# A change to a kernel

A Trainium2 kernel in raw Bass. Each change is traced through the code before it is run; then its result is given, and at the end why.

## The inputs

From the reference program:

~~~python
D_MODEL = 1024
BATCH = 1
SEQ = 4096
DEPTH = 1
CHUNK = 64
GLA_WIDTH = D_MODEL // 2
GLA_HEADS = 4
GLA_DV = GLA_WIDTH // GLA_HEADS
GLA_DK = GLA_DV // 2
GLA_KW = GLA_HEADS * GLA_DK
GLA_LOWRANK = 16
GLA_GATE_NORM = 16.0
HG_WIDTH = D_MODEL // 2
HG_EXPAND = 128
HG_HEADS = HG_WIDTH // HG_EXPAND
HG_DK = HG_EXPAND
HG_DV = HG_WIDTH // HG_HEADS
IN_WIDTHS = [GLA_KW, GLA_KW, GLA_WIDTH, GLA_WIDTH, GLA_LOWRANK,
             HG_WIDTH, HG_WIDTH, HG_WIDTH, HG_WIDTH, 2 * D_MODEL]
IN_TOTAL = int(sum(IN_WIDTHS))
IN_SPLITS = [int(s) for s in np.cumsum(IN_WIDTHS)[:-1]]
EPS = 1e-6
LB_FLOOR = 1e-30
kernel_name = "hybrid_gla_hgrn2_chunk_causal_adaln"
_drawn_inputs = setup_inputs
def setup_inputs(seed: int = 0) -> dict:
    key = jax.random.key(seed)
    ks = jax.random.split(key, 16)
    D = D_MODEL
    nrm = jax.random.normal
    f32 = jnp.float32
    return {
        "x": nrm(ks[0], (BATCH, SEQ, D), f32),
        "c": nrm(ks[1], (BATCH, D), f32),
        "norm_w": 1.0 + 0.02 * nrm(ks[2], (DEPTH, D), f32),
        "ada_w": nrm(ks[3], (DEPTH, D, 3 * D), f32) * D ** -0.5,
        "ada_b": 0.02 * nrm(ks[4], (DEPTH, 3 * D), f32),
        "w_in": nrm(ks[5], (DEPTH, D, IN_TOTAL), f32) * D ** -0.5,
        "gla_wa2": nrm(ks[6], (DEPTH, GLA_LOWRANK, GLA_KW), f32) * GLA_LOWRANK ** -0.5,
        "gla_ba": 0.1 * nrm(ks[7], (DEPTH, GLA_KW), f32),
        "gla_norm_w": 1.0 + 0.02 * nrm(ks[8], (DEPTH, GLA_DV), f32),
        "hgrn_gamma": nrm(ks[9], (DEPTH, HG_WIDTH), f32),
        "hgrn_norm_w": 1.0 + 0.02 * nrm(ks[10], (DEPTH, HG_DV), f32),
        "merge_b": 0.02 * nrm(ks[11], (DEPTH, 2 * D), f32),
        "w_up_gla": nrm(ks[12], (DEPTH, GLA_WIDTH, D), f32) * GLA_WIDTH ** -0.5,
        "w_up_hgrn": nrm(ks[13], (DEPTH, HG_WIDTH, D), f32) * HG_WIDTH ** -0.5,
        "w_out": nrm(ks[14], (DEPTH, D, D), f32) * D ** -0.5,
        "final_norm_w": 1.0 + 0.02 * nrm(ks[15], (D,), f32),
    }
def setup_inputs(seed=0):
    import zlib
    import numpy as np
    out = dict(_drawn_inputs(seed))
    spreads = {}
    factors = {'norm_w': 4.44,
     'gla_ba': 2.875,
     'gla_norm_w': 8.0,
     'hgrn_norm_w': 8.0,
     'merge_b': 8.0,
     'final_norm_w': 2.846}
    for name, (base, spread) in spreads.items():
        noise = np.random.default_rng([zlib.crc32(name.encode()), seed]).standard_normal(out[name].shape)
        drawn = base * np.exp(spread * noise) if base else spread * noise
        out[name] = __import__('jax').numpy.asarray(drawn.astype(out[name].dtype))
    for name, factor in factors.items():
        out[name] = (out[name] * factor).astype(out[name].dtype)
    return out
~~~

## The kernel

This version passes the check below. Parts that the changes do not touch are left out, as marked.

~~~python
import concourse.bass as bass
from concourse import mybir
from contextlib import ExitStack
P = 128
D = 1024
KT = D // P
T = 512
NT = T // P
CHUNK = 64
NC_BLK = T // CHUNK
LR = 16
GKW = 256
GW = GKW + LR
HEADS = 4
EPS = 1e-6
RAW, RING = 4, 3
SLOT_W = 4 * GW
F0, GK0, I0, GV0, GQ0, HQ0, GZ0, HZ0, MG0 = 0, 4, 6, 10, 14, 16, 20, 24, 28
# ... lines 19 to 24 left out
        UP_SLOT[_s] = _j - 1
        _s += 1
# ... lines 27 to 33 stand in the diff
OG_AT = [24, 24, 25, 26, 28, 28, 29, 29]
# ... lines 35 to 44 stand in the diff
    def __init__(self, sem, per, head=0):
        self.sem, self.per, self.head = sem, per, head
    def at(self, b, n):
        return b * self.per + (self.head + n)
def build(nc, x, xt, mod_in, cols, rows, w_stream, ada, out):
    fp32, f32r = mybir.dt.float32, mybir.dt.float32r
    ALU, ACT, AX = mybir.AluOpType, mybir.ActivationFunctionType, mybir.AxisListType
    NB = x.shape[0] // T
    ctx = ExitStack()
    with ctx:
        base = nc.sbuf_base
        top = [(base + 31) // 32 * 32]
        def sb(name, shape, dt, at=None):
            size = 4
            for n in shape[1:]:
                size *= n
            if at is None:
                at = top[0]
                top[0] = (at + size + 31) // 32 * 32
            return nc.alloc_sbuf_tensor_at(name, shape, dt, offset=at)
        def here():
            return top[0]
        def sem(name):
            return ctx.enter_context(nc.semaphore(name))
        def signal(name, per, head=0):
            return Signal(sem(name), per, head)
        h_at = here()
        h_hi = sb("h_hi", [P, KT, T], f32r)
        h_lo = sb("h_lo", [P, KT, T], f32r)
        w_raw = sb("w_raw", [P, RAW, SLOT_W], fp32)
        w_hi = sb("w_hi", [P, RING, SLOT_W], f32r)
        w_lo = sb("w_lo", [P, RING, SLOT_W], f32r)
        o_at = here()
        o_hi = sb("o_hi", [P, 2 * HEADS, T], f32r)
        o_lo = sb("o_lo", [P, 2 * HEADS, T], f32r)
        z_f = sb("z_f", [P, NT, 512], fp32, at=o_at)
# ... lines 81 to 89 left out
        m_hi = sb("m_hi", [P, KT, T], f32r)
        m_lo = sb("m_lo", [P, KT, T], f32r)
# ... lines 92 to 102 left out
        xn = sb("xn", [P, 2, D], fp32, at=q_at)
        xf = sb("xf", [P, 2, 2, T], fp32, at=q_at)
        q_g = sb("q_g", [P, 2, T], fp32)
# ... lines 106 to 111 stand in the diff
        a_cols = sb("a_cols", [P, 6, NC_BLK], fp32)
        gates_at = here()
        gates = sb("gates", [P, 2, 2, T], fp32)
# ... lines 115 to 122 left out
        gate_bc = sb("gate_bc", [P, D], fp32)
# ... lines 124 to 132 left out
        cT, norm_w, merge_b, nw = col[:, 0:8], col[:, 8:16], col[:, 16:32], col[:, 32:34]
# ... lines 134 to 136 left out
        small = sb("small", [P, 8], fp32)
# ... lines 138 to 145 left out
        y_ss = sb("y_ss", [P, NT], fp32)
        y_rs = sb("y_rs", [P, NT], fp32)
        assert top[0] <= nc.sbuf_usable_end, (top[0], nc.sbuf_usable_end)
        def bank(name):
            return ctx.enter_context(nc.psum_tensor(name, [P, 512], fp32))
# ... lines 151 to 160 stand in the diff
        a_done = signal("a_done", 24)
        f_copied = signal("f_copied", 4)
        gk_copied = signal("gk_copied", 4)
        i_copied = signal("i_copied", 4)
        gv_copied = signal("gv_copied", 4)
        z_sig = signal("z_sig", 8)
# ... lines 167 to 169 left out
        hq_used = signal("hq_used", 4)
        mg_used = signal("mg_used", 16, 16)
# ... lines 172 to 178 stand in the diff
        log_a_ready, la_hi_done, la_split = (signal("log_a_ready", 1), signal("la_hi_done", 1),
                                             signal("la_split", 1))
# ... lines 181 to 201 left out
        x_rstd = signal("x_rstd", 4)
        xf_in = [signal(f"xf_in{r}", 32, -32) for r in range(2)]
# ... lines 204 to 211 stand in the diff
        const_in, pool_link, consts = sem("const_in"), sem("pool_link"), sem("consts")
# ... lines 213 to 215 left out
        ada_in = [[sem(f"ada_in{n}{half}") for half in "ab"] for n in range(6)]
        ada_sum, ada_pe, mod_copied, modT, mod_col, c_ready, mod_ready = (
            sem("ada_sum"), sem("ada_pe"), sem("mod_copied"), sem("modT"), sem("mod_col"),
# ... lines 219 to 221 left out
        def wait_tile(eng, b, group, t, s):
            if t < 3:
                eng.wait_ge(a_done.sem, a_done.at(b, 3 * group + t + 1))
            else:
                eng.wait_ge(slot_done.sem, slot_done.at(b, s + 1))
        def pair(j, first):
            return gates[:, j - 2, :, :] if first and j >= 2 else xf[:, j % 2, :, :]
        block = ctx.enter_context(nc.Block())
# ... lines 230 to 238 stand in the diff
            def load_first_x(t):
                sp.dma_start(xy[:, t, :], x[t * P:(t + 1) * P, :]).then_inc(first_x_in[t], 16)
            def load_pair(nb, j, first=False):
                sp.dma_start(pair(j, first), xt[bass.ds(nb * P, P), j * 2 * T:(j + 1) * 2 * T]
                             .rearrange("p (k n) -> p k n", k=2)).then_inc(
                                 first_xf_in[j] if first else xf_in[j % 2].sem, 16)
# ... lines 245 to 273 left out
            for t in range(NT):
                sp.dma_start(wa2[32 * t:32 * t + LR, :], mod_in[:, :]).then_inc(const_in, 16)
            def body(b, last, first=False):
                for s in range(SLOTS):
                    if first and s == 0:
# ... lines 279 to 291 stand in the diff
                        for t in (2, 3):
                            sp.wait_ge(x_sq.sem, x_sq.at(b + 1, t - 1))
                            load_x(b + 1, t)
# ... lines 295 to 303 stand in the diff
            body(0, False, first=True)
            with sp.Fori(1, NB - 1) as b:
                body(b, False)
            body(NB - 1, True)
            sp.wait_ge(out_stored.sem, out_stored.at(NB, 0))
        @block.gpsimd
        def _(pool):
            links = [0]
            def link(ins):
                links[0] += 1
                ins.then_inc(pool_link, 1)
                pool.wait_ge(pool_link, links[0])
# ... lines 316 to 335 left out
            def inverse_root(dst, src, ready):
                k = dst.shape[1]
                nc.gpsimd.tensor_tensor(dst, src, eps_t[:, 0:k], ALU.add).then_inc(pool_pow, 1)
# ... lines 339 to 345 left out
            for t in range(NT):
# ... lines 347 to 367 stand in the diff
        def _(act):
            AF = nc.scalar.activation
            link_at = [None, 0, 0]
            def link(ins):
                link_at[1] += 1
                ins.then_inc(act_link, 1)
# ... lines 374 to 382 stand in the diff
                else:
# ... lines 384 to 388 left out
                nc.scalar.activation(small[:, 0:1], x_ss[:, t:t + 1], ACT.Copy).then_inc(x_sq.sem, 1)
            def h_high(nb, j, first=False):
                act.wait_ge(x_scaled.sem, x_scaled.at(nb, j + 1))
                for kk in range(2):
                    k = 2 * j + kk
                    last = AF(h_hi[:, k, :], pair(j, first)[:, kk, :], ACT.Identity, bias=s_col[:, k:k + 1])
                last.then_inc(h_hi_done.sem, 1)
# ... lines 396 to 417 left out
            def softplus_abs(buf, signals):
                link(AF(buf, buf, ACT.Abs))
# ... lines 420 to 432 stand in the diff
                            AF(lr[:, t, 0:LR], A[t][:, GKW:GW], ACT.Copy)
                            AF(gk[:, t, :], A[t][:, 0:GKW], ACT.Copy).then_inc(gk_copied.sem, 1)
                    if s == I0 + 3:
                        for t in range(NT):
                            wait_tile(act, b, 2, t, s)
                            AF(v_h[:, t, :], A[t][:, :], ACT.Copy).then_inc(i_copied.sem, 1)
                    if s == GV0 + 3:
                        for t in range(NT):
                            wait_tile(act, b, 3, t, s)
                            AF(v_g[:, t, :], A[t][:, :], ACT.Copy).then_inc(gv_copied.sem, 1)
                    for fam, at in ((0, GZ0 + 3), (1, HZ0 + 3)):
                        if s == at:
                            if fam:
                                act.wait_ge(og_ready.sem, og_ready.at(b, 4))
                            for t in range(NT):
                                if fam == 0:
# ... lines 449 to 460 stand in the diff
                        AF(q_g[:, n, :], F[n % 2][:, :], ACT.Copy, scale=0.125).then_inc(gq_used.sem, 1)
                    if HQ0 <= s < GZ0:
# ... lines 463 to 465 left out
                        AF(gates[:, 0, n % 2, :], F[n % 2][:, :], ACT.Sigmoid).then_inc(hq_sig.sem, 1)
                    if s in MG_SLOT:
                        j, g = MG_SLOT[s]
# ... lines 469 to 481 stand in the diff
                    if s == 5:
                        link(AF(flat(t1), flat(t1), ACT.Exp, scale=-1.0))
                        AF(flat(t1), flat(t1), ACT.Ln, bias=1.0).then_inc(f_act.sem, 1)
# ... lines 485 to 487 left out
                    if s == 10:
                        link(AF(flat(t1), flat(t1), ACT.Exp, scale=-1.0))
                        AF(flat(t1), flat(t1), ACT.Ln, bias=1.0).then_inc(f_act.sem, 1)
# ... lines 491 to 512 left out
                    if s == 16:
# ... lines 514 to 517 left out
                        for n in range(2):
                            AF(kexp[:, 2 * n:2 * n + 2, :].rearrange("p t n -> p (t n)"), R[n][:, :],
                               ACT.Exp, scale=keep[:, 0:1]).then_inc(kexp_g.sem, 1)
# ... lines 521 to 526 left out
                    for i in range(8):
                        if s == STEP_AT[i] + 1:
# ... lines 529 to 534 stand in the diff
                                for r in range(2):
                                    last_copy = AF(heads[:, :, r, :], F[r][:, 0:GKW].rearrange("p (q n) -> p q n", q=2),
                                                   ACT.Copy)
                                last_copy.then_inc(o_copied.sem, 1)
                            else:
                                AF(o_tm[:, t, 512:1024], O_BANK[i][:, :], ACT.Copy).then_inc(o_copied.sem, 1)
# ... lines 541 to 543 left out
                            AF(h_tmp[:, 0:4, :].rearrange("p a n -> p (a n)"),
                               o_tm[:, t, fam * 512:(fam + 1) * 512], ACT.Square,
                               scale=P ** -0.5).then_inc(o_sq.sem, 1)
                    for i in range(8):
                        if s == OT_AT[i]:
                            fam, t = divmod(i, 4)
                            act.wait_ge(oT_done.sem, oT_done.at(b, i + 1))
                            src = OT_BANK[i]
                            AF(o_hi[:, 4 * fam:4 * fam + 4, t * P:(t + 1) * P],
                               src[:, :].rearrange("p (a n) -> p a n", a=4), ACT.Copy,
                               scale=nw[:, fam:fam + 1]).then_inc(o_hi_done.sem, 1)
                    if not last:
                        for t in range(NT):
                            if s == XSQ_AT[t]:
# ... lines 558 to 565 stand in the diff
            body(NB - 1, True)
        @block.vector
        def _(dve):
            V = nc.vector
            link_at = [None, 0, 0]
            def link(ins):
                link_at[1] += 1
                ins.then_inc(dve_link, 1)
                dve.wait_ge(dve_link, link_at[0] * DVE_LINKS + (link_at[2] + link_at[1])
                            if link_at[0] is not None else link_at[1])
# ... lines 576 to 582 stand in the diff
                for t in range(NT):
                    last = V.tensor_scalar(h_tmp[:, t, :], ident[:, :], x_rs[:, t:t + 1], None, ALU.mult)
                last.then_inc(x_diag.sem, 1)
            def x_scale(nb, j, first=False):
                tiles = pair(j, first)
                dve.wait_ge(first_xf_in[j] if first else xf_in[j % 2].sem,
# ... lines 589 to 591 left out
                for kk in range(2):
                    k = 2 * j + kk
                    last = V.scalar_tensor_tensor(out=tiles[:, kk, :], in0=tiles[:, kk, :],
# ... lines 595 to 597 left out
            def h_low(nb, j, first=False):
                dve.wait_ge(h_hi_done.sem, h_hi_done.at(nb, j + 1))
                dve.wait_ge(x_scaled.sem, x_scaled.at(nb, j + 1))
                for kk in range(2):
                    k = 2 * j + kk
                    last = V.scalar_tensor_tensor(out=h_lo[:, k, :], in0=pair(j, first)[:, kk, :],
# ... lines 604 to 606 left out
            def ada_partial(n):
                w = ada_w[n]
                dve.wait_ge(ada_in[n][0], 16)
                for k in range(ADA_DVE[n]):
                    if k == 4:
                        dve.wait_ge(ada_in[n][1], 16)
                    if k == 0:
                        ins = V.tensor_scalar(w[:, 0, :], w[:, 0, :], c_act[:, 0:1], None, ALU.mult)
                    else:
                        ins = V.scalar_tensor_tensor(out=w[:, 0, :], in0=w[:, k, :], scalar=c_act[:, k:k + 1],
# ... lines 617 to 648 left out
            dve.wait_ge(mod_col, 4)
# ... lines 650 to 656 stand in the diff
            x_scale(0, 1, first=True)
            h_low(0, 1, first=True)
            for s in range(1, RING):
# ... lines 660 to 671 left out
            def gate_column(n):
# ... lines 673 to 675 left out
                cols_ = slice(n * 512, (n + 1) * 512)
                V.tensor_tensor(gate_bc[:, cols_], F[n][:, :], gate_bc[:, cols_], ALU.add).then_inc(mg_used.sem, 8)
            def over_tiles(row, n):
                return row.unsqueeze(1).broadcast_to([P, NT, n])
            def body(b, last, first=False):
                link_at[0], link_at[1] = b, 0
                for s in range(SLOTS):
                    if s in (GZ0 + 3, HZ0 + 3):
                        fam = (s - GZ0) // 4
                        for t in range(NT):
# ... lines 686 to 706 stand in the diff
                        dve.wait_ge(hq_sig.sem, hq_sig.at(b, n + 1))
                        V.scalar_tensor_tensor(out=q_h[:, n, :], in0=F[n % 2][:, :], scalar=float(P) ** -0.5,
                                               in1=gates[:, 0, n % 2, :], op0=ALU.mult,
                                               op1=ALU.mult).then_inc(hq_used.sem, 1)
                    if s in UP_SLOT:
                        j = UP_SLOT[s]
                        dve.wait_ge(mg_used.sem, mg_used.at(b, 2 * j + 2))
                        for g in range(2):
                            ins = V.tensor_tensor(gates[:, j % 2, g, :], gates[:, j % 2, g, :],
# ... lines 716 to 722 stand in the diff
                    if first and s in (1, 3):
                        gate_partial(s // 2)
                    if first and s in (5, 7):
# ... lines 726 to 733 stand in the diff
                                               op0=ALU.max, op1=ALU.add)
                        link(V.scalar_tensor_tensor(out=z_f[:, :, :], in0=z_f[:, :, :], scalar=0.0,
                                                    in1=t1[:, :, :], op0=ALU.min, op1=ALU.subtract))
                    if s == 7:
                        link(V.tensor_tensor(z_f[:, :, :], z_f[:, :, :], over_tiles(c2, 512), ALU.add))
                    if s == 8:
                        V.tensor_tensor(t1[:, :, :], z_f[:, :, :], over_tiles(c1, 512),
                                        ALU.subtract).then_inc(f_dve.sem, 1)
# ... lines 742 to 754 left out
                    if s == 9:
                        dve.wait_ge(y_done.sem, y_done.at(b, 1))
                        for t in range(NT):
                            ins = V.tensor_tensor(y_g[:, t, :], Y_BANK[t][:, 0:GKW], ba_bc, ALU.add)
# ... lines 759 to 784 left out
                    for i in range(8):
                        if s == STEP_AT[i]:
                            fam, t = divmod(i, 4)
                            dve.wait_ge(dS_done.sem, dS_done.at(b, i + 1))
                            for c in range(2):
                                n = 2 * t + c
                                for g in range(2 if fam == 0 else 4):
                                    if fam == 0:
                                        ins = V.scalar_tensor_tensor(
# ... lines 794 to 796 left out
                                    else:
                                        ins = V.scalar_tensor_tensor(
# ... lines 799 to 824 left out
                    for i in range(8):
                        if s == OT_AT[i]:
# ... lines 827 to 829 left out
                            V.scalar_tensor_tensor(
# ... lines 831 to 833 left out
                                in1=o_hi[:, 4 * fam:4 * fam + 4, frames].bitcast(fp32),
                                op0=ALU.mult, op1=ALU.subtract).then_inc(o_split.sem, 1)
                    if not last:
# ... lines 837 to 848 stand in the diff
                                                   op1=ALU.mult).then_inc(y_ready.sem, 1)
                assert last or link_at[1] == DVE_LINKS, f"DVE_LINKS {link_at[1]}"
            body(0, False, first=True)
# ... lines 852 to 855 left out
        def _(pe):
            mm, tr = nc.tensor.matmul, nc.tensor.transpose
# ... lines 858 to 887 left out
            modulation(3)
# ... lines 889 to 905 stand in the diff
                        last.then_inc(slot_done.sem, 1)
                    elif part == parts - 1:
                        last.then_inc(a_done.sem, 1)
            def feature_major(b, s, dst):
# ... lines 910 to 913 left out
                last.then_inc(slot_done.sem, 1)
            def slot(b, s):
                if s == 19:
                    pe.wait_ge(a_h_in.sem, a_h_in.at(b, 64))
                    pe.wait_ge(a_g_in.sem, a_g_in.at(b, 64))
# ... lines 919 to 927 stand in the diff
                    token_major(b, s, s - GV0, 4, 2, 512, h_, i_copied)
# ... lines 929 to 951 left out
                elif s in UP_SLOT:
# ... lines 953 to 955 left out
                    elif j >= 2:
                        pe.wait_ge(up_used.sem, up_used.at(b, j - 1))
                    for g in range(2):
                        for k in range(HEADS):
                            for n, (iw, ia) in enumerate(PASSES):
                                kk = 4 * g + k
                                last = mm(A[2 * (j % 2) + g][:, :], w_[iw][:, s % RING, kk * P:(kk + 1) * P],
                                          o_[ia][:, kk, :], start=(k == 0 and n == 0),
# ... lines 964 to 975 stand in the diff
                    pe.wait_ge(a_ready.sem, a_ready.at(b, 1))
# ... lines 977 to 1076 left out
                if not last_block and s == XR_AT:
                    root_rows(b + 1)
# ... lines 1079 to 1084 stand in the diff
            body(0, False, first=True)
            with pe.Fori(1, NB - 1) as b:
                body(b, False)
            body(NB - 1, True)
def layout(np, inp):
# ... lines 1090 to 1092 left out
    at, part = 0, {}
    for name, width in (("gq", 256), ("gk", 256), ("gv", 512), ("gz", 512), ("lr", 16), ("hq", 512),
# ... lines 1095 to 1101 stand in the diff
    for s0, m, parts in ((F0, part["hf"], 4), (GK0, np.concatenate([part["gk"], part["lr"]], 1), 2),
                         (I0, part["hi"], 4), (GV0, part["gv"], 4), (GZ0, part["gz"], 4),
                         (HZ0, part["hz"], 4), (OUT0, inp["w_out"][0][:, 0:512], 4),
# ... lines 1105 to 1107 left out
    for i in range(2):
        put(GQ0 + i, part["gq"][:, i * P:(i + 1) * P])
# ... lines 1110 to 1119 stand in the diff
                           as_cols(inp["gla_norm_w"][0]), as_cols(inp["hgrn_norm_w"][0]),
                           as_cols(inp["ada_b"][0][0:2 * D])], 1)
# ... lines 1122 to 1141 left out
~~~

## The check

Each version is built for the chip and then run in the instruction-level simulator with its race detector on. The run must end, and the outputs must be finite and agree with the reference within bounds. A version can fail by a data race, a semaphore race, a deadlock, NaN or inf, wrong values, a read of memory that it has not written, or a refusal by the build. The simulator fills memory that was never written with NaN and refuses most reads of bytes that still belong to an earlier tile. The race detector takes semaphore waits and drains, with what follows from them, as order. Queue order serves between TensorE's matmuls and transposes, except in the row-tile case below; on another engine it does not order a compute instruction's write after an earlier compute instruction's read, whatever the distance. It also counts as data races, when nothing orders them, two engines on one PSUM bank and 32-partition quadrant, reads included; two matmuls from different row tiles of one tiling mode into one bank and quadrant; and two Pool instructions in which different Q7 cores both read or both write the same 16 partitions, the cores being counted from each operand's start partition. A wait on an engine's compute instruction covers its earlier compute instructions. Most reads of SBUF or PSUM bytes last written under another tensor's name are refused, padding included.

## Change 1, to the kernel above

~~~diff
--- before.py
+++ after.py
@@ -27,7 +27,18 @@
 UP_SLOT[_s] = KT - 1
 _s += 1
 OUT0 = _s
-SLOTS = OUT0 + 8
+SLOTS = OUT0 + 14
+FEAT = [0, 4, 1, 5, 2, 6, 3, 7]
+PRODUCTS = [("m", 0, 0, 0, True), ("m", 1, 0, 1, True), ("s", 1, 1, 2, True), ("s", 0, 0, 0, False),
+            ("s", 1, 0, 2, False), ("m", 1, 1, 1, True), ("s", 0, 1, 0, False)]
+B11, T1, B21, T2, B22, T4, T3 = 0, 4, 2, 6, 8, 10, 12
+PIECES = 14
+ADDS = {3: [(0, 0, 0, 0, 0), (0, 1, 1, 0, 0), (1, 0, 0, 0, 1), (1, 1, 1, 0, 2)],
+        6: [(2, 0, 2, 1, 0), (2, 1, 3, 1, 0)],
+        7: [(0, 0, 0, 1, 0), (0, 1, 1, 1, 0)],
+        9: [(2, 0, 0, 1, 7), (2, 1, 1, 1, 8)],
+        11: [(1, 0, 2, 0, 0), (1, 1, 3, 0, 0)],
+        13: [(0, 0, 2, 0, 11), (0, 0, 2, 1, 5), (0, 1, 3, 0, 12), (0, 1, 3, 1, 6)]}
 UP_AT = {j: s for s, j in UP_SLOT.items()}
 MG_AT = {v: s for s, v in MG_SLOT.items()}
 STEP_AT = [GZ0 + i for i in range(8)]
@@ -35,10 +46,14 @@
 OT_AT = [28, 28, 28, 28, 29, 29, 30, 30]
 XSQ_AT = [42, 42, 45, 46]
 XR_AT = 48
-XN_AT = [49, 51, 53, 56]
-assert SLOTS == 60 and SLOTS % RAW == 0 and SLOTS % RING == 0
+X_SCALE_AT = [49, 50, 65, 65]
+H_LOW_AT = [50, 51, 65, 65]
+assert SLOTS == 66 and SLOTS % RING == 0
+RAW_AT = [s % RAW if s < 60 else (s - 60) % 3 for s in range(SLOTS)]
+RAW_NTH = [RAW_AT[:s].count(RAW_AT[s]) for s in range(SLOTS)]
+RAW_NEXT = [next(n for n in range(s + 1, 2 * SLOTS) if RAW_AT[n % SLOTS] == RAW_AT[s]) for s in range(SLOTS)]
 ADA_DVE = [5, 5, 6, 6, 8, 8]
-ACT_LINKS, DVE_LINKS = 14, 23
+ACT_LINKS, DVE_LINKS = 14, 19
 def slot_width(s):
     return SLOT_W if GK0 <= s < I0 else 1024
 class Signal:
@@ -106,6 +121,10 @@
         oraw_at = here()
         o_tm = sb("o_tm", [P, NT, 2 * 512], fp32)
         xy = sb("xy", [P, NT, D], fp32, at=oraw_at)
+        m_raw = sb("m_raw", [P, KT, T], fp32, at=oraw_at)
+        w_b = sb("w_b", [P, 4, 1024], fp32, at=oraw_at)
+        s_hi = sb("s_hi", [P, KT, T], f32r, at=o_at)
+        s_lo = sb("s_lo", [P, KT, T], f32r, at=o_at + 16384)
         ada_w += [sb(f"ada_w{n}", [P, KT, 512], fp32, at=at) for n, at in ((4, oraw_at), (5, m_at + 8192))]
         S_h = sb("S_h", [P, 2, HEADS, P], fp32)
         S_g = sb("S_g", [P, 2, 2, P], fp32)
@@ -151,10 +170,13 @@
         A = [bank(f"A{i}") for i in range(4)]
         F = [bank(f"F{i}") for i in range(2)]
         R = [bank(f"R{i}") for i in range(2)]
+        F_BANK = A[2:4] + F
+        OUT_BANK = [A[0:2], A[2:4], F]
         O_BANK = {4: F[0], 5: F[1], 6: F[1], 7: R[0]}
         Y_BANK = [F[0], F[1], R[0], R[1]]
         OT_BANK = A + R + A[0:2]
-        raw_in = [signal(f"raw_in{r}", SLOTS // RAW * 16) for r in range(RAW)]
+        raw_in = [signal(f"raw_in{r}", RAW_AT.count(r) * 16) for r in range(RAW)]
+        pieces = nc.dram_tensor("pieces", [PIECES, P, 1024], fp32, kind="Internal").ap()
         w_hi_done = signal("w_hi_done", SLOTS)
         w_split = signal("w_split", SLOTS)
         slot_done = signal("slot_done", SLOTS)
@@ -172,7 +194,11 @@
         up_used = signal("up_used", 8)
         m_hi_done = signal("m_hi_done", 8)
         m_split = signal("m_split", 8)
-        out_used = signal("out_used", 8, 8)
+        y_add = signal("y_add", 16, 16)
+        s_sum, s_hi_done = signal("s_sum", 4), signal("s_hi_done", 4)
+        s_lo_pool, s_lo_dve = signal("s_lo_pool", 3), signal("s_lo_dve", 1)
+        b_in = [sem(f"b_in{i}") for i in range(4)]
+        pieces_link, pieces_out = sem("pieces_link"), sem("pieces_out")
         lrT_done, lrT_copied = signal("lrT_done", 1), signal("lrT_copied", 1)
         y_done, y_added = signal("y_done", 1), signal("y_added", 1)
         g_act = signal("g_act", 1)
@@ -204,8 +230,7 @@
         x_diag, xr_done = signal("x_diag", 1), signal("xr_done", 1)
         x_scaled = signal("x_scaled", 4)
         h_hi_done, h_split = signal("h_hi_done", 4), signal("h_split", 4)
-        xy_in = signal("xy_in", 16)
-        y_sum = signal("y_sum", 4)
+        xy_in = [signal(f"xy_in{n}", 32) for n in range(2)]
         y_sq, y_rstd, y_ready = signal("y_sq", 4), signal("y_rstd", 4), signal("y_ready", 4)
         out_stored = signal("out_stored", 64, 64)
         act_link, dve_link = sem("act_link"), sem("dve_link")
@@ -230,9 +255,9 @@
         @block.sync
         def _(sp):
             def load_w(s):
-                r = s % RAW
-                sp.dma_start(w_raw[:, r, 0:slot_width(s)],
-                             w_stream[s, :, 0:slot_width(s)]).then_inc(raw_in[r].sem, 16)
+                r = RAW_AT[s]
+                src = pieces[s - OUT0, :, :] if s >= OUT0 else w_stream[s, :, 0:slot_width(s)]
+                sp.dma_start(w_raw[:, r, 0:slot_width(s)], src).then_inc(raw_in[r].sem, 16)
             def load_x(nb, t):
                 sp.dma_start(xn[:, t % 2, :],
                              x[bass.ds(nb * T + t * P, P), :]).then_inc(xn_in[t % 2].sem, 16)
@@ -279,13 +304,11 @@
                         sp.wait_ge(ada_pe, 4)
                         sp.wait_ge(modT, 4)
                         load_ada(5)
-                    if not (last and s + RAW >= SLOTS):
+                    if not (last and RAW_NEXT[s] >= SLOTS):
                         sp.wait_ge(w_split.sem, w_split.at(b, s + 1))
-                        load_w((s + RAW) % SLOTS)
-                    if s == 38:
-                        sp.wait_ge(slot_done.sem, slot_done.at(b, UP_AT[0] + 1))
-                        sp.dma_start(xy[:, :, :], x[bass.ds(b * T, T), :]
-                                     .rearrange("(t p) d -> p t d", p=P)).then_inc(xy_in.sem, 16)
+                        if RAW_NEXT[s] == OUT0:
+                            sp.wait_ge(pieces_out, PIECES * 16)
+                        load_w(RAW_NEXT[s] % SLOTS)
                     if s in (39, 40) and not last:
                         load_x(b + 1, s - 39)
                     if s == 45 and not last:
@@ -295,9 +318,16 @@
                     if s in (50, 51) and not last:
                         sp.wait_ge(x_sq.sem, x_sq.at(b + 1, s - 47))
                         load_pair(b + 1, s - 50)
-                    if s in (54, 56) and not last:
-                        sp.wait_ge(h_split.sem, h_split.at(b + 1, (s - 52) // 2))
-                        load_pair(b + 1, (s - 50) // 2)
+                    if s in (54, 55) and not last:
+                        sp.wait_ge(h_split.sem, h_split.at(b + 1, s - 53))
+                        load_pair(b + 1, s - 52)
+                    if s in (54, 57):
+                        for t in (0, 1) if s == 54 else (2, 3):
+                            if t < 3:
+                                sp.wait_ge(s_lo_pool.sem, s_lo_pool.at(b, t + 1))
+                            else:
+                                sp.wait_ge(s_lo_dve.sem, s_lo_dve.at(b, 1))
+                            sp.dma_start(xy[:, t, :], x[bass.ds(b * T + t * P, P), :]).then_inc(xy_in[t // 2].sem, 16)
                 for t in range(NT):
                     sp.wait_ge(y_ready.sem, y_ready.at(b, t + 1))
                     sp.dma_start(out[bass.ds(b * T + t * P, P), :], xy[:, t, :]).then_inc(out_stored.sem, 16)
@@ -347,21 +377,86 @@
                 x_tile(0, t)
             head = pw[0]
             PER = 8 + 2 * NT
-            def body(b, last):
+            def out_pieces():
+                G = nc.gpsimd.tensor_tensor
+                steps, stored = [0], [0]
+                def done(ins):
+                    steps[0] += 1
+                    ins.then_inc(pieces_link, 1)
+                    pool.wait_ge(pieces_link, steps[0])
+                def store(i, piece):
+                    stored[0] += 1
+                    pool.dma_start(pieces[piece, :, :], w_b[:, i, :]).then_inc(pieces_out, 16)
+                def gated(i, q):
+                    pool.wait_ge(b_in[i], 16 * (q + 1))
+                    two = w_b[:, i, :].rearrange("p (k n) -> p k n", k=2)
+                    cols_ = slice(512 * (i % 2), 512 * (i % 2) + 512)
+                    done(G(two, two, gate_bc[:, cols_].unsqueeze(1).broadcast_to([P, 2, 512]), ALU.mult))
+                for q in range(2):
+                    if q == 0:
+                        pool.wait_ge(ada_pe, 5)
+                    else:
+                        pool.wait_ge(pieces_out, 16 * stored[0])
+                    for i, part in ((0, 0), (2, 2), (3, 6), (1, 4)):
+                        pool.dma_start(w_b[:, i, :], w_stream[OUT0 + part + q, :, 0:1024]).then_inc(b_in[i], 16)
+                    if q == 0:
+                        pool.wait_ge(mg_used.sem, 16)
+                    for i, piece in ((0, B11), (2, B21), (3, B22)):
+                        gated(i, q)
+                        store(i, piece + q)
+                    gated(1, q)
+                    pool.wait_ge(pieces_out, 16 * stored[0])
+                    done(G(w_b[:, 0, :], w_b[:, 1, :], w_b[:, 0, :], ALU.subtract))
+                    store(0, T1 + q)
+                    done(G(w_b[:, 1, :], w_b[:, 3, :], w_b[:, 1, :], ALU.subtract))
+                    store(1, T3 + q)
+                    done(G(w_b[:, 3, :], w_b[:, 3, :], w_b[:, 0, :], ALU.subtract))
+                    store(3, T2 + q)
+                    done(G(w_b[:, 2, :], w_b[:, 2, :], w_b[:, 3, :], ALU.subtract))
+                    store(2, T4 + q)
+            m_link = signal("m_link", 12)
+            def m_sums(b, jp):
+                G = nc.gpsimd.tensor_tensor
+                early, late = slice(0, T // 2), slice(T // 2, T)
+                a, c = m_raw[:, 2 * jp, :], m_raw[:, 2 * jp + 1, :]
+                pool.wait_ge(m_split.sem, m_split.at(b, 2 * jp + 2))
+                G(c[:, late], a[:, late], c[:, late], ALU.add).then_inc(m_link.sem, 1)
+                pool.wait_ge(m_link.sem, m_link.at(b, 3 * jp + 1))
+                G(a[:, late], a[:, early], a[:, late], ALU.subtract).then_inc(m_link.sem, 1)
+                pool.wait_ge(m_link.sem, m_link.at(b, 3 * jp + 2))
+                G(a[:, early], c[:, late], a[:, early], ALU.subtract).then_inc(m_link.sem, 1)
+                pool.wait_ge(m_link.sem, m_link.at(b, 3 * jp + 3))
+                G(c[:, early], c[:, early], a[:, early], ALU.subtract).then_inc(s_sum.sem, 1)
+            def s_low(b, jp):
+                pool.wait_ge(s_hi_done.sem, s_hi_done.at(b, jp + 1))
+                two = slice(2 * jp, 2 * jp + 2)
+                nc.gpsimd.tensor_tensor(s_lo[:, two, :], m_raw[:, two, :], s_hi[:, two, :].bitcast(fp32),
+                                        ALU.subtract).then_inc(s_lo_pool.sem, 1)
+            def body(b, last, first=False):
                 nonlocal pow_base
                 pw[0] = 0
                 pow_base = lambda n: b * PER + (head + n)
+                if first:
+                    out_pieces()
                 for i in range(8):
                     fam, t = divmod(i, 4)
                     pool.wait_ge(ssq_done.sem, ssq_done.at(b, i + 1))
                     inverse_root(rstd[:, fam, 4 * t:4 * t + 4], ssq[:, fam, 4 * t:4 * t + 4], rstd_ready)
+                m_sums(b, 0)
+                m_sums(b, 1)
                 if not last:
                     for t in range(NT):
                         x_tile(b + 1, t)
+                m_sums(b, 2)
+                s_low(b, 0)
+                s_low(b, 1)
+                m_sums(b, 3)
+                s_low(b, 2)
                 for t in range(NT):
                     pool.wait_ge(y_sq.sem, y_sq.at(b, t + 1))
                     inverse_root(y_rs[:, t:t + 1], y_ss[:, t:t + 1], y_rstd)
-            with pool.Fori(0, NB - 1) as b:
+            body(0, False, first=True)
+            with pool.Fori(1, NB - 1) as b:
                 body(b, False)
             body(NB - 1, True)
         @block.scalar
@@ -374,9 +469,10 @@
                 act.wait_ge(act_link, link_at[0] * ACT_LINKS + (link_at[2] + link_at[1])
                             if link_at[0] is not None else link_at[1])
             def split_hi(b, s):
-                act.wait_ge(raw_in[s % RAW].sem, raw_in[s % RAW].at(b, (s // RAW + 1) * 16))
+                r = RAW_AT[s]
+                act.wait_ge(raw_in[r].sem, raw_in[r].at(b, (RAW_NTH[s] + 1) * 16))
                 n = slot_width(s)
-                AF(w_hi[:, s % RING, 0:n], w_raw[:, s % RAW, 0:n], ACT.Copy).then_inc(w_hi_done.sem, 1)
+                AF(w_hi[:, s % RING, 0:n], w_raw[:, r, 0:n], ACT.Copy).then_inc(w_hi_done.sem, 1)
             def x_square(nb, t, first=False):
                 if first:
                     act.wait_ge(first_x_in[t], 16)
@@ -420,13 +516,23 @@
                 link(AF(buf, buf, ACT.Exp, scale=-1.0))
                 AF(buf, buf, ACT.Ln, bias=1.0).then_inc(signals.sem, 1)
             flat = lambda t: t[:, :, :].rearrange("p t n -> p (t n)")
+            def y_square(b, t):
+                act.wait_ge(y_add.sem, y_add.at(b, (9, 10, 14, 16)[t]))
+                link(AF(gates[:, 1, :, :].rearrange("p a n -> p (a n)"), xy[:, t, :], ACT.Square, scale=D ** -0.5,
+                        accum_out=y_ss[:, t:t + 1]))
+                nc.scalar.activation(small[:, 1:2], y_ss[:, t:t + 1], ACT.Copy).then_inc(y_sq.sem, 1)
+            def s_high(b, jp):
+                act.wait_ge(s_sum.sem, s_sum.at(b, jp + 1))
+                two = slice(2 * jp, 2 * jp + 2)
+                AF(s_hi[:, two, :].rearrange("p k n -> p (k n)"), m_raw[:, two, :].rearrange("p k n -> p (k n)"),
+                   ACT.Copy).then_inc(s_hi_done.sem, 1)
             def body(b, last):
                 link_at[0], link_at[1] = b, 0
                 for s in range(SLOTS):
                     if s == F0 + 3:
                         for t in range(NT):
                             wait_tile(act, b, 0, t, s)
-                            AF(z_f[:, t, :], A[t][:, :], ACT.Copy).then_inc(f_copied.sem, 1)
+                            AF(z_f[:, t, :], F_BANK[t][:, :], ACT.Copy).then_inc(f_copied.sem, 1)
                     if s == GK0 + 1:
                         for t in range(NT):
                             wait_tile(act, b, 1, t, s)
@@ -449,12 +555,6 @@
                                     act.wait_ge(dS_done.sem, dS_done.at(b, t + 1))
                                 wait_tile(act, b, 4 + fam, t, s)
                                 AF(v_g[:, t, :], A[t][:, :], ACT.Sigmoid).then_inc(z_sig.sem, 1)
-                    if s == SLOTS - 1:
-                        for t in range(NT):
-                            act.wait_ge(y_sum.sem, y_sum.at(b, t + 1))
-                            link(AF(gates[:, 1, :, :].rearrange("p a n -> p (a n)"), xy[:, t, :], ACT.Square, scale=D ** -0.5,
-                                    accum_out=y_ss[:, t:t + 1]))
-                            nc.scalar.activation(small[:, 1:2], y_ss[:, t:t + 1], ACT.Copy).then_inc(y_sq.sem, 1)
                     act.wait_ge(slot_done.sem, slot_done.at(b, s + 1))
                     if GQ0 <= s < HQ0:
                         n = s - GQ0
@@ -469,13 +569,21 @@
                         if j >= 2 and g == 0:
                             act.wait_ge(m_split.sem, m_split.at(b, j - 1))
                         AF(gates[:, j % 2, g, :], F[g][:, :], ACT.Sigmoid,
-                           bias=merge_b[:, g * KT + j:g * KT + j + 1]).then_inc(mg_used.sem, 1)
+                           bias=merge_b[:, g * KT + FEAT[j]:g * KT + FEAT[j] + 1]).then_inc(mg_used.sem, 1)
                     if not (last and s + RING >= SLOTS):
                         split_hi(b if s + RING < SLOTS else b + 1, (s + RING) % SLOTS)
                     if s in UP_SLOT:
                         j = UP_SLOT[s]
+                        if j == KT - 1:
+                            for jp in range(3):
+                                s_high(b, jp)
                         act.wait_ge(up_used.sem, up_used.at(b, j + 1))
-                        AF(m_hi[:, j, :], gates[:, j % 2, 0, :], ACT.Copy).then_inc(m_hi_done.sem, 1)
+                        AF(m_hi[:, j, :], m_raw[:, j, :], ACT.Copy).then_inc(m_hi_done.sem, 1)
+                    if s == OUT0:
+                        s_high(b, 3)
+                    if s == OUT0 + 10:
+                        for t in (0, 1):
+                            y_square(b, t)
                     if s == 4:
                         act.wait_ge(f_copied.sem, f_copied.at(b, 4))
                         link(AF(flat(t1), flat(z_f), ACT.Abs))
@@ -529,6 +637,7 @@
                             fam, t = divmod(i, 4)
                             if i == 0:
                                 act.wait_ge(out_stored.sem, out_stored.at(b, 0))
+                                act.wait_ge(pieces_out, PIECES * 16)
                             act.wait_ge(o_done.sem, o_done.at(b, i + 1))
                             if fam == 0:
                                 heads = o_tm[:, t, 0:512].rearrange("p (q r n) -> p q r n", q=2, r=2)
@@ -558,8 +667,12 @@
                                 if t == 0:
                                     act.wait_ge(ssq_done.sem, ssq_done.at(b, 8))
                                 x_square(b + 1, t)
-                        if s in XN_AT:
-                            h_high(b + 1, XN_AT.index(s))
+                        for j in range(4):
+                            if s == X_SCALE_AT[j]:
+                                h_high(b + 1, j)
+                    if s == SLOTS - 1:
+                        for t in (2, 3):
+                            y_square(b, t)
                 assert last or link_at[1] == ACT_LINKS, f"ACT_LINKS {link_at[1]}"
             with act.Fori(0, NB - 1) as b:
                 body(b, False)
@@ -576,7 +689,7 @@
             def split_lo(b, s):
                 dve.wait_ge(w_hi_done.sem, w_hi_done.at(b, s + 1))
                 n = slot_width(s)
-                V.tensor_tensor(w_lo[:, s % RING, 0:n], w_raw[:, s % RAW, 0:n],
+                V.tensor_tensor(w_lo[:, s % RING, 0:n], w_raw[:, RAW_AT[s], 0:n],
                                 w_hi[:, s % RING, 0:n].bitcast(fp32), ALU.subtract).then_inc(w_split.sem, 1)
             def root_diagonals(nb):
                 dve.wait_ge(x_rstd.sem, x_rstd.at(nb, NT))
@@ -650,7 +763,7 @@
             link(V.tensor_scalar(a_col[:, :], s_col[:, KT:2 * KT], 1.0, None, ALU.add))
             V.tensor_tensor(a_col[:, :], a_col[:, :], norm_w, ALU.mult).then_inc(mod_ready, 1)
             dve.wait_ge(mod_ready, 1)
-            V.memset(small[:, 7:8], 0.0).then_inc(out_used.sem, 8)
+            V.memset(small[:, 7:8], 0.0).then_inc(y_add.sem, 16)
             x_scale(0, 0, first=True)
             split_lo(0, 0)
             h_low(0, 0, first=True)
@@ -686,21 +799,6 @@
                             dve.wait_ge(z_sig.sem, z_sig.at(b, 4 * fam + t + 1))
                             V.tensor_tensor(v_g[:, t, :], A[t][:, :], v_g[:, t, :],
                                             ALU.mult).then_inc(z_used.sem, 1)
-                    if s in (OUT0 + 3, OUT0 + 7):
-                        n = (s - OUT0) // 4
-                        if n == 0:
-                            dve.wait_ge(xy_in.sem, xy_in.at(b, 16))
-                        for t in range(NT):
-                            wait_tile(dve, b, 6 + n, t, s)
-                            cols_ = slice(n * 512, (n + 1) * 512)
-                            y_tmp = q_g[:, t % 2, :]
-                            V.tensor_tensor(y_tmp, A[t][:, :], gate_bc[:, cols_], ALU.mult).then_inc(out_used.sem, 1)
-                            dve.wait_ge(out_used.sem, out_used.at(b, 4 * n + t + 1))
-                            ins = V.tensor_tensor(xy[:, t, cols_], xy[:, t, cols_], y_tmp, ALU.add)
-                            if n:
-                                ins.then_inc(y_sum.sem, 1)
-                            else:
-                                link(ins)
                     dve.wait_ge(slot_done.sem, slot_done.at(b, s + 1))
                     if HQ0 <= s < GZ0:
                         n = s - HQ0
@@ -716,7 +814,7 @@
                                                   A[2 * (j % 2) + g][:, :], ALU.mult)
                             if g:
                                 link(ins)
-                        V.tensor_tensor(gates[:, j % 2, 0, :], gates[:, j % 2, 0, :], gates[:, j % 2, 1, :],
+                        V.tensor_tensor(m_raw[:, j, :], gates[:, j % 2, 0, :], gates[:, j % 2, 1, :],
                                         ALU.add).then_inc(up_used.sem, 1)
                     if not (last and s + RING >= SLOTS):
                         split_lo(b if s + RING < SLOTS else b + 1, (s + RING) % SLOTS)
@@ -726,8 +824,21 @@
                         gate_column(s // 7)
                     if s in UP_SLOT:
                         dve.wait_ge(m_hi_done.sem, m_hi_done.at(b, j + 1))
-                        V.tensor_tensor(m_lo[:, j, :], gates[:, j % 2, 0, :], m_hi[:, j, :].bitcast(fp32),
+                        V.tensor_tensor(m_lo[:, j, :], m_raw[:, j, :], m_hi[:, j, :].bitcast(fp32),
                                         ALU.subtract).then_inc(m_split.sem, 1)
+                    if s == OUT0 + 2:
+                        dve.wait_ge(s_hi_done.sem, s_hi_done.at(b, 4))
+                        V.tensor_tensor(s_lo[:, 6:8, :], m_raw[:, 6:8, :], s_hi[:, 6:8, :].bitcast(fp32),
+                                        ALU.subtract).then_inc(s_lo_dve.sem, 1)
+                    if s - OUT0 in ADDS:
+                        i = s - OUT0
+                        if i in (3, 6):
+                            dve.wait_ge(xy_in[i // 6].sem, xy_in[i // 6].at(b, 32))
+                        for pair_, tt, t, half, behind in ADDS[i]:
+                            if behind:
+                                dve.wait_ge(y_add.sem, y_add.at(b, behind))
+                            tile = xy[:, t, half * 512:half * 512 + 512]
+                            V.tensor_tensor(tile, tile, OUT_BANK[pair_][tt][:, :], ALU.add).then_inc(y_add.sem, 1)
                     if s == 6:
                         dve.wait_ge(f_act.sem, f_act.at(b, 1))
                         V.scalar_tensor_tensor(out=pk[:, :, :], in0=z_f[:, :, :], scalar=0.0, in1=t1[:, :, :],
@@ -837,12 +948,13 @@
                         if s == XR_AT - 1:
                             root_diagonals(b + 1)
                         for j in range(4):
-                            if s == XN_AT[j]:
+                            if s == X_SCALE_AT[j]:
                                 x_scale(b + 1, j)
-                            if s == XN_AT[j] + 1:
+                        for j in range(4):
+                            if s == H_LOW_AT[j]:
                                 h_low(b + 1, j)
-                    if s == 59:
-                        for t in range(NT):
+                    if s in (OUT0 + 12, OUT0 + 13):
+                        for t in (0, 1) if s == OUT0 + 12 else (2, 3):
                             dve.wait_ge(y_rstd.sem, y_rstd.at(b, t + 1))
                             V.scalar_tensor_tensor(out=xy[:, t, :], in0=xy[:, t, :], scalar=y_rs[:, t:t + 1],
                                                    in1=fnw_bc[:, :], op0=ALU.mult,
@@ -889,17 +1001,20 @@
             mod_transpose(3)
             root_rows(0)
             PASSES = ((0, 0), (0, 1), (1, 0))
-            h_, w_, o_, m_ = (h_hi, h_lo), (w_hi, w_lo), (o_hi, o_lo), (m_hi, m_lo)
-            def token_major(b, s, part, parts, k_per, width, src, free, free_n=(1, 2, 3, 4)):
+            h_, w_, o_, m_, s_ = (h_hi, h_lo), (w_hi, w_lo), (o_hi, o_lo), (m_hi, m_lo), (s_hi, s_lo)
+            def token_major(b, s, part, parts, k_per, width, src, free, free_n=(1, 2, 3, 4), banks=A):
                 if s < GK0:
                     pe.wait_ge(h_split.sem, h_split.at(b, s + 1))
                 for t in range(NT):
                     if part == 0:
-                        pe.wait_ge(free.sem, free.at(b, free_n[t]))
+                        if s == GK0 and t < 2:
+                            pe.wait_ge(y_add.sem, y_add.at(b, 0))
+                        else:
+                            pe.wait_ge(free.sem, free.at(b, free_n[t]))
                     for kk in range(k_per):
                         k = part * k_per + kk
                         for n, (ia, iw) in enumerate(PASSES):
-                            last = mm(A[t][:, 0:width], src[ia][:, k, t * P:(t + 1) * P],
+                            last = mm(banks[t][:, 0:width], src[ia][:, k, t * P:(t + 1) * P],
                                       w_[iw][:, s % RING, kk * width:(kk + 1) * width],
                                       start=(k == 0 and n == 0), stop=(k == KT - 1 and n == 2))
                     if t == NT - 1:
@@ -919,9 +1034,9 @@
                     pe.wait_ge(kexp_g.sem, kexp_g.at(b, 2))
                 pe.wait_ge(w_split.sem, w_split.at(b, s + 1))
                 if s < GK0:
-                    token_major(b, s, s - F0, 4, 2, 512, h_, out_used, (-3, -2, -1, 0))
+                    token_major(b, s, s - F0, 4, 2, 512, h_, y_add, (-5, -4, -4, -4), F_BANK)
                 elif s < I0:
-                    token_major(b, s, s - GK0, 2, 4, GW, h_, f_copied)
+                    token_major(b, s, s - GK0, 2, 4, GW, h_, f_copied, (0, 0, 1, 2))
                 elif s < GV0:
                     token_major(b, s, s - I0, 4, 2, 512, h_, gk_copied)
                 elif s < GQ0:
@@ -964,12 +1079,31 @@
                                           stop=(k == HEADS - 1 and n == 2))
                     last.then_inc(slot_done.sem, 1)
                 else:
-                    n, part = divmod(s - OUT0, 4)
-                    if n == 0:
-                        pe.wait_ge(m_split.sem, m_split.at(b, 2 * part + 2))
-                        token_major(b, s, part, 4, 2, 512, m_, up_used, (7, 7, 8, 8))
-                    else:
-                        token_major(b, s, part, 4, 2, 512, m_, out_used)
+                    n, q = divmod(s - OUT0, 2)
+                    kind, f, half, pair_, fresh = PRODUCTS[n]
+                    if q == 0 and n < 2:
+                        pe.wait_ge(up_used.sem, up_used.at(b, 7 + n))
+                    if n < 2:
+                        pe.wait_ge(m_split.sem, m_split.at(b, 4 * q + 3 + n))
+                    if n == 2:
+                        if q == 0:
+                            pe.wait_ge(mg_used.sem, mg_used.at(b, 16))
+                            pe.wait_ge(s_lo_pool.sem, s_lo_pool.at(b, 2))
+                        else:
+                            pe.wait_ge(s_lo_pool.sem, s_lo_pool.at(b, 3))
+                            pe.wait_ge(s_lo_dve.sem, s_lo_dve.at(b, 1))
+                    if q == 0 and n >= 3:
+                        pe.wait_ge(y_add.sem, y_add.at(b, (2, 6, 4, 8)[n - 3]))
+                    src = m_ if kind == "m" else s_
+                    for tt in range(2):
+                        at = half * (T // 2) + tt * P
+                        for kk in range(2):
+                            for n_, (ia, iw) in enumerate(PASSES):
+                                last = mm(OUT_BANK[pair_][tt][:, :], src[ia][:, 2 * (2 * q + kk) + f, at:at + P],
+                                          w_[iw][:, s % RING, kk * 512:(kk + 1) * 512],
+                                          start=(fresh and q == 0 and kk == 0 and n_ == 0),
+                                          stop=(q == 1 and kk == 1 and n_ == 2), skip_group_check=True)
+                    last.then_inc(slot_done.sem, 1)
             def increments(b, i):
                 fam, t = divmod(i, 4)
                 if i == 0:
@@ -1079,6 +1213,8 @@
             def body(b, last, first=False):
                 for s in range(SLOTS):
                     slot(b, s)
+                    if first and s == 4:
+                        pe.wait_ge(f_copied.sem, f_copied.at(b, 4))
                     if first and s in (4, 6):
                         modulation(4 + s // 6)
                     hosted(b, s, last)
@@ -1095,7 +1231,7 @@
                         ("hf", 512), ("hi", 512), ("hz", 512), ("mg", 2048)):
         part[name] = w[:, at:at + width]
         at += width
-    stream = np.zeros((SLOTS, P, SLOT_W), w.dtype)
+    stream = np.zeros((OUT0 + 8, P, SLOT_W), w.dtype)
     def put(s, m):
         k = m.shape[0] // P
         stream[s, :, 0:k * m.shape[1]] = m.reshape(k, P, -1).transpose(1, 0, 2).reshape(P, -1)
@@ -1110,10 +1246,10 @@
     for i in range(4):
         put(HQ0 + i, part["hq"][:, i * P:(i + 1) * P])
     for s, (j, g) in MG_SLOT.items():
-        put(s, part["mg"][:, g * D + j * P:g * D + (j + 1) * P])
+        put(s, part["mg"][:, g * D + FEAT[j] * P:g * D + (FEAT[j] + 1) * P])
     up = np.concatenate([inp["w_up_gla"][0], inp["w_up_hgrn"][0]], 0)
     for s, j in UP_SLOT.items():
-        put(s, up[:, j * P:(j + 1) * P])
+        put(s, up[:, FEAT[j] * P:(FEAT[j] + 1) * P])
     def as_cols(v):
         return v.reshape(-1, P).T
     cols = np.concatenate([as_cols(inp["c"][0]), as_cols(inp["norm_w"][0]), as_cols(inp["merge_b"][0]),
~~~

### Trace

1. Hunks in order.
- Constants: SLOTS 60 to 66, FEAT, PRODUCTS, piece indices, ADDS, RAW_AT/NTH/NEXT; DVE_LINKS 23 to 19.
- SBUF: m_raw and w_b alias oraw_at (with o_tm, xy, ada_w4); s_hi, s_lo alias o_at (with o_hi/o_lo, z_f).
- PSUM: F_BANK = A2, A3, F0, F1; OUT_BANK pairs.
- Semaphores: raw_in per-slot, y_add (16, head 16), s_sum, s_hi_done, s_lo_pool, s_lo_dve, b_in, pieces_link, pieces_out, xy_in pair, m_link; DRAM `pieces`.
- SP: load_w from pieces, x residual loads in two halves.
- Pool: out_pieces, m_sums, s_low. ACT: y_square, s_high, F_BANK. DVE: adds, m_raw. PE: seven products of half size.
- Layout: stream of OUT0+8 slots, FEAT order.

2. Algebra. Write m's feature halves as f=0 (FEAT 0..3) and f=1 (FEAT 4..7); early tokens give A11, A12, late A21, A22. `m_sums`: c.late = A21+A22 = S1; a.late = A11−A21 = S3; a.early = S1−A11 = S2; c.early = A12−S2 = S4. Weights: parts 0, 2, 6, 4 go to w_b 0, 2, 3, 1, so B11, B21, B22, B12. T1 = B12−B11; T3 = B22−B12; T2 = B22−T1; `w_b[:,2]` = B21−T2 = −T4. The Winograd form is consistent.

3. Products by slot pair: n=0 B11 with m f0 early, P1 in pair 0; n=1 B21 (piece 2) with A12, P2 in pair 1; n=2 T1 (piece 4) with S1 (s f=1 late), P5 in pair 2; n=3 T2 (6) with S2, P6 added into pair 0; n=4 T2 with S2 again would need piece 6, but piece index is s−OUT0 = 8 for n=4, B22. PRODUCTS[3] is ("s",0,0,0): S2 with T2 at 6. PRODUCTS[4] is ("s",1,0,2): S4 with B22 at 8, into pair 2. PRODUCTS[5] ("m",1,1,1): A22 with piece 10, T4, into pair 1. PRODUCTS[6] ("s",0,1,0): S3 with T3 (12) into pair 0. Stored T4 = B21−T2.

4. Sums. Step 3 ADDS: pair 0 (P1) to tiles 0, 1 half 0; pair 1 (P2) to the same: C11. ADDS 6 (slot 6 is n=3 q=0, so pair 2 holds P5): to tiles 2, 3? Entries (2,0,2,1,0) add P5 to late, half 1. At 7 pair 0 holds P1+P6 = U2, to tiles 0, 1 half 1. At 9 pair 2 holds P5+P3: early half 1, giving C12 = U2+P5+P3. At 11 pair 1 = A22·T4: late half 0. Was pair 1 fresh there: yes. At 13 pair 0 = U2+P7 = U3: late half 0 (U3 + A22(B21−T2) = C21) and late half 1 (U3+P5 = C22). The values agree.

5. Does the ADDS read race the next write of a bank? y_add counts: slot 3: 1 to 4; slot 6: 5, 6; slot 7: 7, 8; slot 9: 9, 10; slot 11: 11, 12; slot 13: 13 to 16. PE waits: n=3 needs 2, n=4 needs 6, n=5 needs 4, n=6 needs 8. Each covers the adds from its bank. The `behind` values 7, 8 point at tile 0/1 half 1; 11, 12 at late half 0; 5, 6 at late half 1. Slot 3's third entry reads (0,0) half 0 written by count 1, and the fourth count 2; both hold. Entry (0,0,2,1,5) after (0,0,2,0,11) is right.

6. Is PSUM accumulation across slots with other matmuls in between safe? Each pair has its own banks, and `start=False` in n=3 resumes on pair 0 with bits set by P1; pair 1 or F matmuls touch other banks. Hosted work in OUT slots: root_rows at XR_AT = 48. OUT0 = 52, as the old SLOTS was OUT0+8 = 60. R banks host it, by the Y/R split; the lines are left out.

7. y_square waits: 9, 10, 14, 16 for t = 0..3. Tile 0's adds end at 9 (counts 1, 3, 7, 9), tile 1 at 10, tile 2 at 5, 11, 13, 14, tile 3 at 6, 12, 15, 16. Good. At OUT0+10 gates[:,1] is overwritten: last read by DVE up stage, before up_used 8, which ACT waited. After y_square, the x path uses xf, not gates, except for `first`.

8. RAW ring: slots 60 to 65 use 0, 1, 2, 0, 1, 2; counts 0: 17, 1: 17, 2: 17, 3: 15; total 66. RAW_NEXT for 57 (slot 1) is 61, for 59 (slot 3) is 69, that is next block slot 3. For 63, 66. For 56, 60; 58, 62; 62, 65. `load_w(RAW_NEXT % SLOTS)` waits w_split at s+1. RAW_NEXT[s] == OUT0 at s=48: pieces_out 224 awaited there; later pieces are loaded later on SP. Does slot 53 load come at s=49, after that wait? Yes. Out pieces stored 14 = 12+2: per q B11, B21, B22, T1, T3, T2, T4, seven, so 14. Good. In the last block, RAW_NEXT[s] >= SLOTS is skipped.

9. RING: 66 % 3 = 0. Split order: s+RING, prefetch for next block; w_hi reuse after slot_done. Load order on SP is by s; the wait w_split(s+1) precedes. The SP also waits at s=54 on s_lo_pool 1, 2 and at s=57 on s_lo_pool 3 and s_lo_dve. Deadlock? s_lo_dve is issued by DVE at OUT0+2 = 54, after slot_done 55, and before split_lo of slots 58 on. At s=57 SP first loads RAW_NEXT[57] = 61. s_low(2) needs s_hi_done 3 (ACT in slot 51) and m_sums(3) before it; the latter needs m_split 8, slot 51 DVE. All precede. Pool's x_tile(b+1, t) sits before m_sums(2): it waits x_sq at steps 42, 42, 45, 46, fed by load_x waits. Those are ahead of slot 51. x_sq t=2 reads xn loaded at s=39, 40, 45; fine.

10. PE n=2 q=0 at slot 56 waits s_lo_pool 2: needs s_hi_done 1, 2, in ACT at UP slot j=7 (slot 51); m_sums(0..2) before s_low. s_high(2) waits s_sum 3, which needs m_split 6; done. But ACT's s_high(2) comes before `up_used` 8 on ACT; m_sums(2) needs j=5's m_split. No cycle. s_high(3) at OUT0 waits s_sum 4, which needs m_split 8, DVE slot 51. Closed.

11. s_hi overwrites o_hi: s_hi 16 KiB (8·512·4), o_hi 2·4·512·4 = 16 KiB. PE's last read of o is UP slot 51; s_high runs after ACT's wait for slot_done 52 (`slot_done.at(b, s+1)` at j=7). Good. s_lo after s_hi_done. z_f of the next block over s_hi: ACT writes at slot 3 after a_done of block b+1, behind PE's S products. DVE's read of s_hi (s_lo_dve) was waited by PE, likewise Pool. Names: o_hi is rewritten before read.

12. m_raw over o_tm: 8·512·4 = 16 KiB, both. Slot of m_raw[0] write, UP j=0: o_tm's last readers are PE transposes (OT at 28..30) and before. UP_AT[0] is after 38ish or earlier? The removed code awaited slot_done UP_AT[0]+1 at s=38 before loading xy over the same bytes, which covered ada/o_tm readers. OT_AT ends at 30, and UP slots need o_split 8, so PE's transposes precede up matmul j=0; DVE's m_raw write waits slot_done. ACT's square read of o_tm precedes rstd and the transposes. Closed.

13. xy over m_raw: tile t covers bytes t·4 KiB, m_raw k=2t, 2t+1. SP waits s_lo_pool t+1, which follows s_hi t, m_hi (ACT), m_lo. m_hi reads m_raw by ACT before m_hi_done, which DVE waits before m_split, which Pool waits. s_low's in-order waits cover. s_lo_dve for t=3 likewise waits s_hi_done 4. Good.

14. m_sums: m_split 2jp+2 covers m_lo's and m_hi's reads of both. ACT's gates reuse waits m_split j−1: now the gates are read only before up_used; stricter than needed. In m_sums c.late is updated by two ops chained by m_link 3 per jp, 12 per block. After first G, others wait. s_sum last covers all. Good.

15. Block-start bank claims. F0 slot uses F_BANK with y_add (-5,-4,-4,-4) and head 16: at(b,−5) = 16b+11, for A2; pair 1 tt=0 read last at count 11; A3 at 12; F banks at 10. Good. GK0 A0, A1 wait y_add 16(b+1) = all of the previous block; A2/A3 wait f_copied 1, 2. But t=2 of F0 waiting y_add 12 when block 0: memset gives 16; good. DVE increments from memset are awaited too.
F banks later: gate modulations (first) use F[n] after s=4; added wait f_copied 4. F in GQ slots after F_BANK: GQ0 = 14 waits are left out; I0 and GK0 do not use F. Y_BANK at slot ~9 uses F, and waits are partly unseen; y depends on lrT copied, following f_copied on ACT in order.

16. wait_tile for F0: a_done 1..3 for t<3, slot_done for t=3; a_done per 24: groups were 8 with 0..7 (F, GK, I, GV, GZ, HZ, OUT0, OUT1) at 3 each = 24. OUT groups no longer increment a_done: six groups give 18 per block. The constant `a_done = signal("a_done", 24)` stands in the unaltered line beside the banks hunk. 17. Does anything else raise a_done to 24? The printed increments are in `token_major` only, at `elif part == parts - 1`, three tiles per group; `feature_major` and the new OUT branch raise slot_done alone. Block 0 thus ends at 18. In block 1, F0's group brings it to 21, while ACT at slot 3 waits `a_done.at(1, 1)` = 25. PE in GK0, tile 2, waits f_copied.at(1, 1) = 5, which only that ACT copy gives. No GK tile can finish its last part, so 25 is not reached. PE and ACT wait on each other.

18. Remaining places: DVE links lose four from the removed adds, 23 to 19, matching. pieces_link and b_in counts (16, then 32) hold.

19. Forecast: block 0 should run through, its a_done waits needing at most 18. Block 1 should then stop at its first F copy on every schedule, since the semaphore's period of 24 no longer matches the 18 increments. No race found above would be met before it.

Verdict before the run: it deadlocks (chance of passing: 4 in 100).

### Result

The version deadlocked.

~~~text
DeadlockException: Deadlock detected!
simulate(): machine quiescent with 43 timeline(s) still parked — deadlock:
  core 0 I-1106: parked on SemWait { wait: SyncWait { sync_type: semaphore, id: 163, ant_name: Some("ssq_done"), wait_mode: sem_ge_reg, wait_value: None, wait_reg: Some("Pool_tmp_1103") }, receive_overhead_ns: 35 }
  core 0 I-1482: parked on SemWait { wait: SyncWait { sync_type: semaphore, id: 107, ant_name: Some("a_done"), wait_mode: sem_ge_reg, wait_value: None, wait_reg: Some("Activation_tmp_1479") }, receive_overhead_ns: 8 }
  core 0 I-3424: parked on SemWait { wait: SyncWait { sync_type: semaphore, id: 104, ant_name: Some("w_hi_done"), wait_mode: sem_ge_reg, wait_value: None, wait_reg: Some("DVE_tmp_3421") }, receive_overhead_ns: 7 }
  core 0 I-358: parked on SemWait { wait: SyncWait { sync_type: semaphore, id: 105, ant_name: Some("w_split"), wait_mode: sem_ge_reg, wait_value: None, wait_reg: Some("SP_tmp_355") }, receive_overhead_ns: 0 }
  core 0 I-6757: parked on SemWait { wait: SyncWait { sync_type: semaphore, id: 108, ant_name: Some("f_copied"), wait_mode: sem_ge_reg, wait_value: None, wait_reg: Some("PE_tmp_6598") }, receive_overhead_ns: 29 }
[cut]
~~~

## Trying a fix

Step 17 found this: Activation is parked on `a_done` (id 107), PE on `f_copied` (id 108). A block raises 18, but the period stayed 24 after the change took both output groups off `a_done`. The period must become 18; groups 0 to 5 keep their offsets.

~~~diff
--- before.py
+++ after.py
@@ -181,5 +181,5 @@
         w_split = signal("w_split", SLOTS)
         slot_done = signal("slot_done", SLOTS)
-        a_done = signal("a_done", 24)
+        a_done = signal("a_done", 18)
         f_copied = signal("f_copied", 4)
         gk_copied = signal("gk_copied", 4)
~~~

With period 18, `a_done.at(1, 1)` is 19, which the first F tile of block 1 supplies; the highest offset still waited on, in HZ's group, is 17. The copies then release `f_copied`, and the other parked engines follow. No space or instruction is added. The risk is what the deadlock hid: bank and buffer reuse across blocks, the loop's later counts and the final values. The printed counts for `y_add`, `m_link`, `xy_in` and `raw_in` fit their periods, so a pass is likely. Chance of passing: 83 in 100.

The patched version passed the check.

The run confirms that period 18 frees block 1, and that nothing hidden failed this check; the patched version was not run on a chip. The patch cures the fault, adds no order and gives up nothing of the change. The forecast's "highest offset" is wrong: HZ's group 5 waits at `t` = 2 for `3 * group + t + 1` = 18, not 17; 18 increments supply it. The printed code shows no other constant to mend.

## Why change 1 failed

`at` returns `b * self.per + (self.head + n)`, so `per` has to equal the increments of one block. Before the change eight `token_major` groups raised three each, so 24 was right; `wait_tile` then found the base that it assumed in every block. Six groups give 18.

The code's arithmetic decides this. A chip would hang too (not run): the Trainium skill's page "Debugging Trainium Hangs" lists unsatisfiable semaphore waits as a cause.

The trace in hindsight. The trace's forecast was right, for the right cause; steps 16 and 17 decided it, and both recount correctly. Three side remarks are false, without bearing on the verdict: step 6 lists `root_rows` at slot 48 under the OUT slots, which begin at 52; step 9 has `x_sq` at t = 2 read `xn` as loaded at slots 39, 40 and 45, whereas `load_x(b + 1, t)` for t = 2 is issued at slot 45 alone; and step 14 says that `c.late` is updated by two ops, whereas `m_sums` writes each of the four quarters once, in four ops chained by three `m_link` waits. Step 6 (banks of the hosted work) and part of step 15 (GQ0 and Y_BANK waits) rested on left-out lines, as did step 12 (`o_split` before the up products). The patched version keeps everything but the one constant, so its pass settles those doubts for this check, though not for a chip.

To carry over. When a change adds, removes or reroutes increments of a semaphore whose waits are offset by a fixed count per block, recount the increments of one block and compare them with that constant, then evaluate the first wait of the second block.
